# A change to a kernel

A Trainium2 kernel in raw Bass. Each change is traced through the code before it is run; then its result is given, and at the end why.

## The inputs

From the reference program:

~~~python
D_MODEL = 1024
BATCH = 1
SEQ = 1024
DEPTH = 1
ATTN_HEAD_DIM = 64
ATTN_WIDTH = D_MODEL // 2
ATTN_HEADS = ATTN_WIDTH // ATTN_HEAD_DIM
DILATION_PATTERNS = ((128, 1), (512, 4), (2048, 16))
ATTN_BLOCK = 128
REL_BUCKETS = 32
REL_MAX_DISTANCE = 2048
HGRN_HEAD_DIM = 128
HGRN_WIDTH = D_MODEL - ATTN_WIDTH
HGRN_HEADS = HGRN_WIDTH // HGRN_HEAD_DIM
HGRN_CHUNK = 64
MIX_WIDTH = ATTN_WIDTH + HGRN_WIDTH
IN_SPLITS = (ATTN_WIDTH, 2 * ATTN_WIDTH, 3 * ATTN_WIDTH,
             3 * ATTN_WIDTH + HGRN_WIDTH, 3 * ATTN_WIDTH + 2 * HGRN_WIDTH,
             3 * ATTN_WIDTH + 3 * HGRN_WIDTH)
IN_PROJ_WIDTH = 3 * ATTN_WIDTH + 4 * HGRN_WIDTH
N_EXPERTS = 32
TOP_K = 4
D_EXPERT = D_MODEL
SWIGLU_LIMIT = 7.0
SWIGLU_ALPHA = 1.702
EXPERT_BLOCK = 128
RMS_EPS = 1e-5
kernel_name = 'hybrid_dilated_attn_hgrn2_moe_block'
_drawn_inputs = setup_inputs
def setup_inputs(seed: int = 0) -> dict:
    key = jax.random.key(seed)
    ks = jax.random.split(key, 16)
    f32 = jnp.float32
    def nrm(k, shape, scale):
        return jax.random.normal(k, shape, f32) * scale
    return {
        'x': nrm(ks[0], (BATCH, SEQ, D_MODEL), 1.0),
        'norm_mix_w': 1.0 + nrm(ks[1], (DEPTH, D_MODEL), 0.02),
        'w_in': nrm(ks[2], (DEPTH, D_MODEL, IN_PROJ_WIDTH), D_MODEL ** -0.5),
        'rel_bias': nrm(ks[3], (REL_BUCKETS, ATTN_HEADS), 0.5),
        'hgrn_lb_logits': nrm(ks[4], (DEPTH + 1, HGRN_WIDTH), 1.0),
        'hgrn_norm_w': 1.0 + nrm(ks[5], (DEPTH, HGRN_HEAD_DIM), 0.02),
        'w_out': nrm(ks[6], (DEPTH, MIX_WIDTH, D_MODEL), MIX_WIDTH ** -0.5),
        'norm_ffn_w': 1.0 + nrm(ks[7], (DEPTH, D_MODEL), 0.02),
        'router_w': nrm(ks[8], (DEPTH, D_MODEL, N_EXPERTS), D_MODEL ** -0.5),
        'router_b': nrm(ks[9], (DEPTH, N_EXPERTS), 0.01),
        'w_gate_up': nrm(ks[10], (DEPTH, N_EXPERTS, D_MODEL, 2 * D_EXPERT), D_MODEL ** -0.5),
        'b_gate_up': nrm(ks[11], (DEPTH, N_EXPERTS, 2 * D_EXPERT), 0.01),
        'w_down': nrm(ks[12], (DEPTH, N_EXPERTS, D_EXPERT, D_MODEL), D_EXPERT ** -0.5),
        'b_down': nrm(ks[13], (DEPTH, N_EXPERTS, D_MODEL), 0.01),
        'final_norm_w': 1.0 + nrm(ks[14], (D_MODEL,), 0.02),
    }
def setup_inputs(seed=0):
    import zlib
    import numpy as np
    out = dict(_drawn_inputs(seed))
    spreads = {}
    factors = {'b_gate_up': 8.0, 'b_down': 8.0, 'final_norm_w': 2.878}
    for name, (base, spread) in spreads.items():
        noise = np.random.default_rng([zlib.crc32(name.encode()), seed]).standard_normal(out[name].shape)
        drawn = base * np.exp(spread * noise) if base else spread * noise
        out[name] = __import__('jax').numpy.asarray(drawn.astype(out[name].dtype))
    for name, factor in factors.items():
        out[name] = (out[name] * factor).astype(out[name].dtype)
    return out
~~~

## The kernel

This version passes the check below. Parts that the changes do not touch are left out, as marked.

~~~python
from contextlib import ExitStack
import numpy as np
import concourse.bass as bass
from concourse import mybir
F32 = mybir.dt.float32
F16 = mybir.dt.float16
I32 = mybir.dt.int32
U32 = mybir.dt.uint32
U8 = mybir.dt.uint8
ALU = mybir.AluOpType
ACT = mybir.ActivationFunctionType
AX_X = mybir.AxisListType.X
P = 128
S = 1024
D = 1024
TT = S // P
KD = D // P
AH, HD = 8, 64
GH_N = 4
NEXP, TOPK = 32, 4
# ... lines 21 to 23 left out
NEG = -1e30
LEVELS = 7
# ... lines 26 to 39 stand in the diff
COLUMN = {"qa": 0, "ka": 512, "va": 1024, "qh": 1536, "fh": 2048, "ih": 2560, "gh": 3072}
CHUNKS = [(kind, part) for part in range(2) for kind in ("fh", "qh", "ih", "gh")]
CHUNKS += [(kind, part) for kind in ("ka", "qa", "va") for part in range(2)]
HGRN_FROM, HGRN_END = 8, 48
GROUPS = 4 * len(CHUNKS)
# ... lines 45 to 51 stand in the diff
        same = (i[:, None] // (2 * h)) == (i[None, :] // (2 * h))
        masks[:, level] = same & ((i[:, None] // h) % 2 == 0) & ((i[None, :] // h) % 2 == 1)
    dist = S - 1 - np.arange(LROW)
    n = np.maximum(dist, 0)
    exact = BUCKETS // 2
    large = exact + (np.log(np.maximum(n, 1) / exact) / np.log(MAX_DISTANCE / exact)
                     * (BUCKETS - exact)).astype(np.int32)
    bucket = np.where(n < exact, n, np.minimum(large, BUCKETS - 1))
    times = sum(((dist >= 0) & (dist % d == 0) & (dist // d <= w // d)).astype(np.int64) for w, d in PATTERNS)
# ... lines 61 to 67 stand in the diff
    ids[..., 2] = 4 * tok
    pad = np.zeros((TABLE, COLS), np.int32)
    pad[:, 0] = S + np.arange(TABLE) % CAP
    pad[:, 2] = 4 * pad[:, 0]
    pad = pad.reshape(P, TABLE_P)
# ... lines 73 to 84 stand in the diff
        def sem(name):
            return ctx.enter_context(nc.semaphore(name))
        ctx.enter_context(nc.allow_non_contiguous_dma(reason="small per-partition vectors"))
        RX = sb("RX", [P, 8192])
        RW = sb("RW", [P, 4096])
        RP = sb("RP", [P, 28672])
        RT = sb("RT", [P, 8704])
        RQ = sb("RQ", [P, 512])
        xnT = RX[:, :].bitcast(F16).rearrange("p (m k s) -> p m k s", m=2, k=KD)
# ... lines 94 to 111 left out
        QS = halves_of(words("gh"), "p (f two s) -> p f two s", f=4, two=2)
# ... lines 113 to 122 left out
        DE = [RT[:, 1024:2048], RT[:, 2048:3072]]
        X = [RT[:, 3072:4096], RT[:, 4096:5120]]
        KT = RT[:, 5120:6144]
        QD = RT[:, 6144:7168]
        A = RT[:, 7168:8192]
# ... lines 128 to 143 left out
        def two(ap):
            return ap.bitcast(F16).rearrange("p (m k s) -> p m k s", m=2, k=KD)
        xT, actT = two(RT[:, 0:1280]), two(RT[:, 1280:2560])
        oT = RT[:, 2560:3840].rearrange("p (k s) -> p k s", k=KD)
        xg, xgr = RT[:, 3840:4864], RT[:, 4864:5120]
        xgh = xg.bitcast(F16).rearrange("p (m n) -> p m n", m=2)
        xgrh = xgr.bitcast(F16)
        xT_rest = RT[:, 0:1280].bitcast(F16).rearrange("p (g c s) -> p g c s", g=4, c=4)[:, :, :, P:CAP]
        og, og2 = RT[:, 5888:6912], RT[0:32, 6912:7936]
        gate, up, sig, actf = ([RW[:, at + 320 * b:at + 320 * b + 320].rearrange("p (f s) -> p f s", f=2) for b in range(2)]
# ... lines 154 to 160 stand in the diff
        hnw = sb("hnw", [P, 1])
        lbl = sb("lbl", [P, 2, GH_N])
        lb, omlb, lbt = sb("lb", [P, GH_N]), sb("omlb", [P, GH_N]), sb("lbt", [P, 4, GH_N])
        rw = sb("rw", [P, KD, NEXP])
# ... lines 165 to 171 stand in the diff
        dl, hss, hrs = sb("dl", [P, TT]), sb("hss", [P, TT]), sb("hrs", [P, TT])
# ... lines 173 to 179 stand in the diff
        vals = RQ[:, 3 * P:3 * P + 64].rearrange("p (t v) -> p t v", t=TT)
        idx = RQ[:, 3 * P + 64:4 * P].bitcast(U32).rearrange("p (t v) -> p t v", t=TT)
        idxf = sb("idxf", [P, TT, 8])
        rkk = sb("rkk", [P, TOPK, TT])
        slots = sb("slots", [P, TT * TOPK], I32)
        gts, gsum = sb("gts", [P, TT, TOPK]), sb("gsum", [P, TT])
        icol = sb("icol", [P, 3])
# ... lines 187 to 192 stand in the diff
        PS = ctx.enter_context(nc.psum_tensor("PS", [P, 8, 512], F32))
        turned = [PS[:, 6 + m, :].bitcast(F16).rearrange("p (k s) -> p k s", k=KD) for m in range(2)]
        turned_rest = PS[:, 0, 0:256].bitcast(F16)
        def pair(n):
            return PS[:, 2 * n:2 * n + 2, :].rearrange("p b n -> p (b n)")
        lrow_dram = nc.dram_tensor("lrow_dram", [AH, LROW], F32)
        shifted_dram = nc.dram_tensor("shifted_dram", [AH, P, LROW], F32)
        xn_dram = nc.dram_tensor("xn_dram", [S, D], F32)
        table = nc.dram_tensor("table", [TABLE, COLS], I32)
# ... lines 202 to 209 left out
        ones_set, xg_set = sem("ones_set"), sem("xg_set")
# ... lines 211 to 227 left out
        gexp_in, gexp, mask_ready, rank_done = sem("gexp_in"), sem("gexp"), sem("mask_ready"), sem("rank_done")
        slots_ready, icol_ready, items_mm, items_ready = (sem(n) for n in ("slots_ready", "icol_ready", "items_mm", "items_ready"))
        table_pad, table_in = sem("table_pad"), sem("table_in")
# ... lines 231 to 234 left out
        tok_in, xg_in, x_act, x_dve, o_rows = (sem(n) for n in ("tok_in", "xg_in", "x_act", "x_dve", "o_rows"))
        x_turned, o_turned, part_ready = sem("x_turned"), sem("o_turned"), sem("part_ready")
        pairs_in, place_copied = sem("pairs_in"), sem("place_copied")
# ... lines 238 to 247 stand in the diff
            SCHEDULE.append(("group", g))
            if HGRN_FROM <= g < HGRN_END:
# ... lines 250 to 265 left out
        def load_w_in(sp, n):
            kind, part = CHUNKS[n // 4]
            at = COLUMN[kind] + 256 * part
            rows = w_in[0, 2 * P * (n % 4):2 * P * (n % 4 + 1), at:at + 256]
# ... lines 270 to 280 left out
        def attention_half(g, m):
            kind, part = CHUNKS[g // 4]
            bank = proj_bank(g)
# ... lines 284 to 296 left out
        def _(sp):
# ... lines 298 to 326 left out
            for f in range(4):
                for b in range(2):
                    rows = slice(HD * b, HD * b + HD)
                    for m in range(2):
                        half = slice(HD * m, HD * m + HD)
                        sp.dma_start(QS[half, f, b, :], QA[rows, m, f, :]).then_inc(stack_in[f], 16)
                        sp.dma_start(KH[half, f, b, :], KA[rows, 0, f, :]).then_inc(stack_in[f], 16)
                        sp.dma_start(KL[half, f, b, :], KA[rows, 1, f, :]).then_inc(stack_in[f], 16)
            sp.wait_ge(proj_done, GROUPS)
            sp.wait_ge(shifted_out, 16 * AH)
            for h in range(AH):
                if h >= 2:
                    sp.wait_ge(att_m, 8 * (h - 1))
                sp.dma_start(BT[h % 2], bass.AP(shifted_dram, h * P * LROW + P - 1, [[LROW - 1, P], [1, S]])).then_inc(bt_in[h % 2], 16)
                if h == 0:
                    sp.wait_ge(proj_out, GROUPS)
                    sp.dma_start(w2b, norm_ffn_w[0].partition_broadcast(P)).then_inc(w2b_in, 16)
# ... lines 344 to 346 left out
                    sp.dma_start(wraw[k % 2], w_out[0, P * k:P * (k + 1), :]).then_inc(wraw_in[k % 2], 16)
            sp.wait_ge(pv_done, ITEMS_A)
# ... lines 349 to 354 stand in the diff
            for t in range(TT):
                sp.wait_ge(xn2_lo, t + 1)
                sp.dma_start(xn_dram[t * P:(t + 1) * P, :], xn2h[t % 2]).then_inc(xn2_out[t % 2], 16)
                sp.dma_start(h_dram[t * P:(t + 1) * P, :], H[:, t, :]).then_inc(h_out, 16)
            sp.wait_ge(items_ready, 3)
            n = sp.value_load(items[0:1, 2, 0:1], min_val=NEXP, max_val=MAX_ITEMS)
            with sp.Fori(0, n) as i:
                now = sp.value_load(items[0:1, 1, bass.ds(i, 1)], min_val=0, max_val=NEXP - 1)
# ... lines 363 to 370 left out
            sp.dma_start(wfb, final_norm_w.partition_broadcast(P)).then_inc(wfb_in, 16)
            sp.wait_ge(y_out, 32 * n)
# ... lines 373 to 375 left out
        def _(pool):
            for dst_ap, src in (
# ... lines 378 to 393 stand in the diff
            pool.tensor_tensor(ident16[:, :], ident[:, :], ident[:, :], ALU.mult).then_inc(ones_set, 1)
# ... lines 395 to 399 left out
            pool.memset(zero[:, :], 0).then_inc(o_rows, 1)
            pool.memset(xg, 0.0).then_inc(xg_set, 1)
            pool.memset(xgr, 0.0).then_inc(xg_set, 1)
# ... lines 403 to 423 stand in the diff
                pool.tensor_tensor(to[:, 0:1], src[:, 0:1], zero[0:n, :], ALU.add).then_inc(done, 1)
                pool.tensor_tensor(to[:, 1:2].bitcast(F32), src[:, 1:2].bitcast(F32), zero[0:n, :].bitcast(F32), ALU.add).then_inc(done, 1)
            def load_tokens(at):
                pool.dma_start(tok[:, :], table[bass.ds(at, P), 0:2]).then_inc(tok_in, 16)
# ... lines 428 to 468 stand in the diff
            def win_hi_part(n):
# ... lines 470 to 495 left out
            def evacuate(g):
                for n in quarters_at(g):
                    win_hi_part(n)
                kind, part = CHUNKS[g // 4]
                act.wait_ge(proj_done, g + 1)
                bank = proj_bank(g)
                if kind in ("qa", "ka", "va"):
                    to, src = attention_half(g, 0)
                elif kind in ("fh", "qh"):
                    half, ft = divmod(g % 4, 2)
                    to, src = by_feature(kind)[:, 2 * part + ft, 512 * half:512 * half + 512], bank
                else:
                    t = 2 * (g % 4)
                    to = by_token(kind)[:, t:t + 2, 256 * part:256 * part + 256]
# ... lines 510 to 580 left out
            def xn2_hi_part(t):
# ... lines 582 to 584 left out
                act.activation(xn2h[t % 2].bitcast(F16)[:, 0:D], xn2[t % 2], ACT.Copy).then_inc(xn2_hi, 1)
            for t in range(TT):
# ... lines 587 to 592 left out
                if t >= 1:
                    xn2_hi_part(t - 1)
# ... lines 595 to 602 stand in the diff
                    if q == 0:
                        act.wait_ge(w_load[c % 3], 32 * i + 16 * (c // 3) + 16)
                        if 3 <= c <= 6:
                            act.wait_ge(gu_done, 8 * i + 2 * c - 4)
                        if c == 7:
                            act.wait_ge(dn_done, 4 * i + 2)
                    act.activation(to[:, 0, 2 * q:2 * q + 2, :], src[:, 2 * q:2 * q + 2, :], ACT.Copy, scale=WS).then_inc(hi_done, 1)
            def put_x(turned_before):
                act.wait_ge(x_turned, turned_before + 1)
# ... lines 612 to 620 stand in the diff
                act.activation(warm[:, :], lane[:, :], ACT.Sigmoid).then_inc(warmed, 1)
                act.wait_ge(warmed, i + 1)
# ... lines 623 to 629 left out
                def put_o(q):
                    act.wait_ge(dn_done, 4 * i + q + 1)
                    for f in range(2):
                        act.activation(oT[:, 2 * q + f, :], PS[:, 4 + q % 2, CAP * f:CAP * (f + 1)], ACT.Identity,
                                       bias=bcur[:, 16 + 2 * q + f:17 + 2 * q + f], scale=1.0 / WS).then_inc(dn_free, 1)
# ... lines 635 to 684 left out
        def _(dve):
            steps = [0]
            def link(ins):
                steps[0] += 1
                ins.then_inc(dve_step, 1)
                dve.wait_ge(dve_step, steps[0])
            def win_lo_part(n):
                dve.wait_ge(win_hi, n + 1)
                q, to = n % 4, win[n // 4 % 2]
# ... lines 694 to 736 left out
            def scaled(hd, m):
# ... lines 738 to 743 left out
                if m < LEVELS:
# ... lines 745 to 749 left out
                    dve.tensor_tensor(xr, er, qr, ALU.mult).then_inc(h_x, 1)
                elif m == 7:
                    dve.tensor_tensor(X[1], DE[1], FH[:, hd, :], ALU.mult).then_inc(h_x, 1)
                else:
                    dve.wait_ge(h_e, 10 * hd + 10)
                    dve.tensor_tensor(QD, DE[0], QH[:, hd, :], ALU.mult).then_inc(h_x, 1)
            def head_start(hd):
# ... lines 757 to 759 left out
                dve.tensor_scalar(FH[:, hd, :], FH[:, hd, :], -1.0, 1.0, ALU.mult, ALU.add).then_inc(h_k, 1)
                for b in range(TT):
                    ins = dve.tensor_tensor_scan(Cb[:, b, :], ones[:, :], DE[0][:, b * P:(b + 1) * P], 0.0, ALU.mult, ALU.add)
                ins.then_inc(h_d, 1)
# ... lines 764 to 766 left out
                scaled(hd, 0)
            def step(s):
# ... lines 769 to 775 stand in the diff
                    if j + 1 <= 7:
                        difference(hd, j + 1)
# ... lines 778 to 780 left out
                if j <= 7:
                    dve.wait_ge(h_step, s + 1)
                    to = A.rearrange("p (b t) -> p b t", b=TT)
                    src = pair(s % 2).rearrange("p (b t) -> p b t", b=TT)
                    if j == 0:
                        ins = dve.tensor_tensor(to, src, ident[:, :].unsqueeze(1).to_broadcast([P, TT, P]), ALU.mult)
                    else:
                        dve.wait_ge(h_dve_out, 10 * hd + j)
                        ins = dve.copy_predicated(to, masks[:, j - 1, :].unsqueeze(1).to_broadcast([P, TT, P]), src)
                    ins.then_inc(h_dve_out, 1)
# ... lines 791 to 795 left out
                if j == 9:
# ... lines 797 to 801 left out
                    for b in range(1, TT - 1):
                        ins = dve.scalar_tensor_tensor(sa[:, b + 1, :], sa[:, b, :], dl[:, b:b + 1], su[:, b, :], ALU.mult, ALU.add)
# ... lines 804 to 815 left out
            def attention_lo(g):
# ... lines 817 to 819 left out
                to, _ = attention_half(g, 1)
                if kind == "va":
                    dve.scalar_tensor_tensor(to[:, 0], src[:, 0], proj_scale(kind), hi[:, 0], ALU.mult, ALU.subtract)
                    to, src, hi = to[:, 1], src[:, 1], hi[:, 1]
# ... lines 824 to 902 left out
            for t in range(TT):
                dve.wait_ge(op_done, t + 1)
                dve.scalar_tensor_tensor(H[:, t, :], pair(t % 2), 1.0 / WS, H[:, t, :], ALU.mult, ALU.add).then_inc(h_done, 1)
# ... lines 906 to 915 left out
            for t in range(TT):
                link(dve.max(vals[:, t, :], lg[:, t, :]))
                link(dve.max_index(idx[:, t, :], vals[:, t, :], lg[:, t, :]))
            link(dve.tensor_copy(idxf[:, :, :], idx[:, :, :]))
            dve.tensor_tensor(gts[:, :, :], vals[:, :, 0:TOPK], vals[:, :, 0:1].to_broadcast([P, TT, TOPK]),
                              ALU.subtract).then_inc(gexp_in, 1)
            for k in range(TOPK):
                link(dve.tensor_tensor(oh[:, k], experts[:, :].unsqueeze(1).to_broadcast([P, TT, NEXP]),
# ... lines 924 to 967 stand in the diff
                    dve.wait_ge(hi_done, 24 * i + 4 * c + q + 1)
                    dve.scalar_tensor_tensor(to[:, 1, 2 * q:2 * q + 2, :], src[:, 2 * q:2 * q + 2, :], WS,
                                             to[:, 0, 2 * q:2 * q + 2, :], ALU.mult, ALU.subtract).then_inc(lo_done, 1)
            def put_x(turned_before):
                dve.wait_ge(x_turned, turned_before + 2)
# ... lines 973 to 981 stand in the diff
            with dve.Fori(0, n) as i:
                e = dve.value_load(items[0:1, 1, bass.ds(i, 1)], min_val=0, max_val=NEXP - 1)
                dve.wait_ge(dn_free, 8 * i + 1)
                dve.tensor_copy(bcur[:, :], biasT[:, :, bass.ds(e, 1)].rearrange("p f a -> p (f a)")).then_inc(bcur_ready, 1)
                dve.wait_ge(bcur_ready, 2 * i + 1)
                dve.tensor_scalar(bcur[:, 8:16], bcur[:, 8:16], WS, None, ALU.add).then_inc(bcur_ready, 1)
                dve.wait_ge(bcur_ready, 2 * i + 2)
                def gates(half, b):
                    dve.wait_ge(gu_done, 8 * i + 4 * half + b + 1)
                    for f in range(2):
                        k = 4 * half + 2 * b + f
                        ins = dve.tensor_scalar(gate[b][:, f, :], PS[:, b, CAP * f:CAP * (f + 1)], bcur[:, k:k + 1], WS * LIMIT,
                                                ALU.add, ALU.min)
                    ins.then_inc(gu_free, 1)
                def product(half, b):
                    dve.wait_ge(sig_ready, 4 * i + 2 * half + b + 1)
                    dve.wait_ge(gu_free, 8 * i + 4 * half + b + 1)
                    dve.scalar_tensor_tensor(sig[b], gate[b], 1.0 / (WS * WS), sig[b], ALU.mult, ALU.mult).then_inc(prod_ready, 1)
                def ups(half, b):
                    dve.wait_ge(gu_done, 8 * i + 4 * half + b + 3)
                    for f in range(2):
                        k = 8 + 4 * half + 2 * b + f
                        ins = dve.tensor_scalar(up[b][:, f, :], PS[:, 2 + b, CAP * f:CAP * (f + 1)], bcur[:, k:k + 1],
# ... lines 1005 to 1052 left out
        def _(pe):
            def turn_bias():
                pe.wait_ge(consts_in, 16 * N_CONST)
                pe.wait_ge(xnT_ready, 7)
                for f in range(24):
                    rows = bgu_rows if f < 16 else bdn_rows
# ... lines 1059 to 1158 left out
            def scores(a):
# ... lines 1160 to 1166 left out
                for at in range(0, w, 512):
                    end = min(w, at + 512)
                    to, q = pair(a % 2)[:, at:end], QS[:, f, b, n * P:(n + 1) * P]
# ... lines 1170 to 1181 left out
            def values(a):
# ... lines 1183 to 1187 left out
                to = PS[:, 6 + quad % 2, P * (a % 4):P * (a % 4 + 1)]
# ... lines 1189 to 1238 left out
            def logits(t):
                pe.wait_ge(xn2T_ready, t + 1)
                for k in range(KD):
                    mm = pe.matmul(PS[:, 6, NEXP * t:NEXP * (t + 1)], xn2T[t % 2][:, P * k:P * (k + 1)], rw[:, k, :],
                                   start=(k == 0), stop=(k == KD - 1))
                mm.then_inc(lg_done, 1)
            for t in range(TT + 2):
                if t < TT:
                    out_rows(t)
                if t >= 2:
# ... lines 1249 to 1266 stand in the diff
                        mm = pe.transpose(turned[m][:, k, :], xgh[:, m, P * k:P * (k + 1)], ident16[:, :])
                    mm.then_inc(x_turned, 1)
                for c in range(4):
                    mm = pe.transpose(turned_rest[:, P * c:P * (c + 1)], xgrh[:, P * c:P * (c + 1)], ident16[:, :])
                mm.then_inc(x_turned, 1)
            def three(to, w, cols, moving, tiles=range(KD)):
                for k in tiles:
                    for m, (a, b) in enumerate(((0, 0), (0, 1), (1, 0))):
# ... lines 1275 to 1284 stand in the diff
                    pe.wait_ge(hi_done, 24 * i + 4 * c + 4)
                    pe.wait_ge(lo_done, 24 * i + 4 * c + 4)
# ... lines 1287 to 1289 left out
                    if c == 1:
                        pe.wait_ge(o_rows, 4 * i + 1)
# ... lines 1292 to 1299 left out
                pe.wait_ge(xg_in, 32 * i + 64)
# ... lines 1301 to 1354 left out
~~~

## The check

Each version is built for the chip and then run in the instruction-level simulator with its race detector on. The run must end, and the outputs must be finite and agree with the reference within bounds. A version can fail by a data race, a semaphore race, a deadlock, NaN or inf, wrong values, a read of memory that it has not written, or a refusal by the build. The simulator fills memory that was never written with NaN and refuses most reads of bytes that still belong to an earlier tile.

## Change 1, to the kernel above

~~~diff
--- before.py
+++ after.py
@@ -26,14 +26,17 @@
 STEPS = LEVELS + 5
 LROW = S + P
 CAP = 160
-ROUNDS = -(-S // CAP)
-STRIDE = ROUNDS * CAP
+OVER = 160
+ROUNDS = -(-(S - CAP) // OVER)
+STRIDE = CAP + OVER * (ROUNDS - 1) + CAP
 PAD_ROW = NEXP * STRIDE
 TABLE = -(-(PAD_ROW + CAP) // P) * P
 COLS = 4
 TABLE_P = TABLE * COLS // P
 PAIRS = NEXP * ROUNDS
-MAX_ITEMS = NEXP + S * TOPK // CAP
+MAX_ITEMS = NEXP + S * TOPK // OVER
+FIRST_ITEMS = 2
+MARK = 2000.0
 LIMIT, ALPHA = 7.0, 1.702
 WS = 1024.0
 PSCALE = 16384.0
@@ -45,7 +48,7 @@
 def constant_arrays():
     i = np.arange(P)
     ident = np.eye(P, dtype=np.float32)
-    before = (i[:, None] < i[None, :]).astype(np.float32)
+    before = (i[:, None] < i[None, :]).astype(np.float16)
     masks = np.zeros((P, LEVELS, P), np.float32)
     for level in range(LEVELS):
         h = 64 >> level
@@ -61,7 +64,14 @@
     onehot = ((bucket[None] == np.arange(BUCKETS)[:, None]) & (times > 0)[None]).astype(np.float32)
     log_times = np.where(times > 0, np.log(np.maximum(times, 1)), NEG).astype(np.float32)
     e, r = np.arange(PAIRS) // ROUNDS, np.arange(PAIRS) % ROUNDS
-    pairs = np.stack([np.where(r > 0, CAP * r + 0.5, -0.5), (np.arange(PAIRS) - PAIRS) * CAP, e]).astype(np.float32)
+    pairs = np.stack([OVER * r + 0.5, e * STRIDE - PAD_ROW + OVER * r, e]).astype(np.float32)
+    key = NEXP - 1.0 - np.arange(NEXP)
+    key[0:FIRST_ITEMS] += 2.0 ** (18 - np.arange(FIRST_ITEMS))
+    rows = np.concatenate([MARK + np.arange(P), np.tile(MARK + np.arange(P, CAP), 4), key, np.arange(NEXP) * STRIDE - PAD_ROW]).astype(np.float32)
+    misc = np.zeros((P, 4), np.float32)
+    misc[:, 0], misc[:, 1] = i, i // 32
+    misc[0:NEXP, 2] = key
+    token = (np.arange(TT)[None] * P + i[:, None]).astype(np.float16)
     ids = np.zeros((P, TT, TOPK, COLS), np.int32)
     tok = np.arange(TT)[None, :, None] * P + i[:, None, None]
     ids[..., 0] = tok
@@ -73,12 +83,12 @@
     return {
         "c_ident": ident, "c_before": before, "c_masks": masks.reshape(P, LEVELS * P),
         "c_onehot": onehot, "c_times": log_times[None], "c_pairs": pairs.reshape(1, 3 * PAIRS),
-        "c_lane": i[:, None].astype(np.float32), "c_experts": np.arange(NEXP, dtype=np.float32)[None],
+        "c_misc": misc, "c_rows": rows[None], "c_token": token, "c_experts": np.arange(NEXP, dtype=np.float32)[None],
         "c_ids": ids.reshape(P, -1), "c_pad": pad, "c_quart": (i[:, None] // 32).astype(np.int32),
     }
 def build(nc, x, norm_mix_w, w_in, rel_bias, hgrn_lb_logits, hgrn_norm_w, w_out, norm_ffn_w, router_w,
           router_b, w_gate_up, b_gate_up, w_down, b_down, final_norm_w, c_ident, c_before, c_masks,
-          c_onehot, c_times, c_pairs, c_lane, c_experts, c_ids, c_pad, c_quart, out):
+          c_onehot, c_times, c_pairs, c_misc, c_rows, c_token, c_experts, c_ids, c_pad, c_quart, out):
     with ExitStack() as ctx:
         def sb(name, shape, dt=F32):
             return ctx.enter_context(nc.sbuf_tensor(name, shape, dt))
@@ -154,7 +164,9 @@
                                for at in (0, 640, 1280, 1920))
         last = RP[:, region["qa"]:region["qa"] + 4096]
         osq, wfb, ot = last[:, 0:1024], last[:, 1024:2048], [last[:, 2048:3072], last[:, 3072:4096]]
-        ident, before, ones = sb("ident", [P, P]), sb("before", [P, P]), sb("ones", [P, P])
+        ident, ones = sb("ident", [P, P]), sb("ones", [P, P])
+        before16, ones16 = sb("before16", [P, P], F16), sb("ones16", [P, P], F16)
+        token16 = sb("token16", [P, TT], F16)
         ident16, warm = sb("ident16", [P, P], F16), sb("warm", [P, 1])
         masks = sb("masks", [P, LEVELS, P], U8)
         relb = sb("relb", [BUCKETS, AH])
@@ -165,7 +177,10 @@
         rb = sb("rb", [P, NEXP])
         biasT = sb("biasT", [P, 24, NEXP])
         pairs = RT[:, 3072:3072 + 3 * PAIRS].rearrange("p (a b) -> p a b", a=3)
-        lane = sb("lane", [P, 1])
+        misc = sb("misc", [P, 4])
+        lane, fourth = misc[:, 0:1], misc[:, 1:2]
+        slot_row, key_row, first_row = RT[:, 5120:5376], RT[:, 5376:5408], RT[:, 5408:5440]
+        rows_c = RT[:, 5120:5440]
         experts = sb("experts", [P, NEXP])
         ids = sb("ids", [P, TT * TOPK, COLS], I32)
         ss, rs = sb("ss", [P, TT]), sb("rs", [P, TT])
@@ -173,7 +188,13 @@
         am, az = sb("am", [P, 8 * AH]), sb("az", [P, 8 * AH])
         def spare(at, n):
             return RT[:, at:at + n]
-        lg, mask, macc, rk = (spare(2048 + 256 * c, 256).rearrange("p (t e) -> p t e", t=TT) for c in range(4))
+        lg, mask = (spare(2048 + 256 * c, 256).rearrange("p (t e) -> p t e", t=TT) for c in range(2))
+        rk = spare(2560, 288).rearrange("p (t e) -> p t e", t=TT + 1)
+        mask16 = spare(2848, 128).bitcast(F16).rearrange("p (t e) -> p t e", t=TT)
+        found = [RW[:, 1024 + 1024 * b:2048 + 1024 * b].bitcast(F16).rearrange("p (t s) -> p t s", t=TT) for b in range(FIRST_ITEMS)]
+        wanted = spare(2976, 16).rearrange("p (t e) -> p t e", e=FIRST_ITEMS)
+        keys, over, first_of, first_v = (spare(5440 + 32 * c, NEXP) for c in range(4))
+        smaller, keyc, isum = spare(5568, 16).bitcast(F16), spare(5584, 1), spare(5585, 4)
         flags, posn, picked = (spare(7936 + PAIRS * c, PAIRS) for c in range(3))
         oh = hsq.rearrange("p (k t e) -> p k t e", k=TOPK, t=TT)
         items = RQ[0:1, 0:3 * P].bitcast(I32).rearrange("p (a b) -> p a b", a=3)
@@ -187,6 +208,7 @@
         bcur = sb("bcur", [P, 24])
         tok, tok2 = sb("tok", [P, 2], I32), sb("tok2", [32, 2], I32)
         tokr, part, quart = sb("tokr", [P, 1], I32), sb("part", [P, 1], I32), sb("quart", [P, 1], I32)
+        found_tok, found_part = sb("found_tok", [P, FIRST_ITEMS], I32), sb("found_part", [P, FIRST_ITEMS], I32)
         dst, dst2 = sb("dst", [P, 2], I32), sb("dst2", [32, 2], I32)
         place, place2 = sb("place", [P, 2], I32), sb("place2", [32, 2], I32)
         zero, idle = sb("zero", [P, 1], I32), sb("idle", [P, 2], I32)
@@ -238,10 +260,12 @@
         dn_done, dn_free, bcur_ready, dst_copied, y_out = (sem(n) for n in ("dn_done", "dn_free", "bcur_ready", "dst_copied", "y_out"))
         dve_step, act_step, pool_step = sem("dve_step"), sem("act_step"), sem("pool_step")
         y_in = [sem(f"y_in{t}") for t in range(TT)]
+        rows_in, picks, picked_mm, idx_ready = sem("rows_in"), sem("picks"), sem("picked_mm"), sem("idx_ready")
+        col_done, smaller_ready, order_done = sem("col_done"), sem("smaller_ready"), sem("order_done")
         h_out, pad_out, ids_ready = sem("h_out"), sem("pad_out"), sem("ids_ready")
         oss_done, o_ready = sem("oss_done"), sem("o_ready")
         o_out = [sem(f"o_out{b}") for b in range(2)]
-        N_CONST = 15
+        N_CONST = 16
         X2 = x[0]
         SCHEDULE, spread = [], HGRN_END - HGRN_FROM
         for g in range(GROUPS):
@@ -349,6 +373,7 @@
             sp.dma_start(H, X2.rearrange("(t p) d -> p t d", p=P)).then_inc(h_in, 16)
             sp.wait_ge(h_dve_out, 10 * GH_N)
             sp.dma_start(RT[:, 3072:3072 + 3 * PAIRS], c_pairs[0, :].partition_broadcast(P)).then_inc(pairs_in, 16)
+            sp.dma_start(rows_c, c_rows[0, :].partition_broadcast(P)).then_inc(rows_in, 16)
             sp.wait_ge(tr_done, len(PIECES))
             for c in range(3):
                 load_expert_chunk(sp, 0, c)
@@ -378,16 +403,17 @@
                 (bgu_rows, b_gate_up[0]), (bdn_rows, b_down[0]),
                 (onehot, c_onehot), (ltimes, c_times[0, :].partition_broadcast(AH)), (relb[:, :], rel_bias),
                 (lbl[:, :, :], hgrn_lb_logits.rearrange("l (h p) -> p l h", p=P)), (masks_f, c_masks),
-                (hnw[:, :], hgrn_norm_w[0].rearrange("(p a) -> p a", a=1)), (before[:, :], c_before),
+                (hnw[:, :], hgrn_norm_w[0].rearrange("(p a) -> p a", a=1)), (before16[:, :], c_before),
                 (rw[:, :, :], router_w[0].rearrange("(k p) e -> p k e", p=P)),
                 (rb[:, :], router_b[0].partition_broadcast(P)),
-                (lane[:, :], c_lane),
+                (misc[:, :], c_misc), (token16[:, :], c_token),
                 (experts[:, :], c_experts[0, :].partition_broadcast(P)),
                 (ids[:, :, :].rearrange("p a b -> p (a b)"), c_ids), (quart[:, :], c_quart),
             ):
                 pool.dma_start(dst_ap, src).then_inc(consts_in, 16)
             pool.dma_start(table[:, :].rearrange("(p r) c -> p (r c)", p=P), c_pad).then_inc(table_pad, 16)
             pool.memset(ones[:, :], 1.0).then_inc(ones_set, 1)
+            pool.memset(ones16[:, :], 1.0).then_inc(ones_set, 1)
             pool.wait_ge(ident_in, 16)
             pool.wait_ge(consts_in, 16 * N_CONST)
             pool.tensor_copy(masks[:, :, :].rearrange("p l t -> p (l t)"), masks_f).then_inc(ones_set, 1)
@@ -403,21 +429,8 @@
             pool.wait_ge(xg_set, 2)
             pool.dma_start(h_dram[S:S + P, :], xg).then_inc(pad_out, 16)
             pool.dma_start(h_dram[S + P:S + CAP, :].rearrange("r (g n) -> (r g) n", g=4), xgr).then_inc(pad_out, 16)
-            pool.wait_ge(ids_ready, 1)
-            for n in range(TT * TOPK):
-                if n % TT == 0:
-                    pool.wait_ge(slots_ready, n // TT + 1)
-                j = TOPK * (n % TT) + n // TT
-                pool.indirect_dma_start(
-                    table[:, :], bass.IndirectOffsetOnAxis(ap=slots[:, j:j + 1], axis=0),
-                    ids[:, j, :], None, bounds_check=PAD_ROW - 1, oob_is_err=False).then_inc(table_in, 16)
-            pool.wait_ge(table_in, 16 * TT * TOPK)
             for b in range(2):
                 pool.wait_ge(xn2_out[b], 16 * TT // 2)
-            pool.wait_ge(items_ready, 3)
-            pool.wait_ge(pad_out, 32)
-            pool.wait_ge(h_out, 16 * TT)
-            pool.wait_ge(o_rows, 1)
             last_row, last_place, last_part = pool.to_reg(S - 1), pool.to_reg(S + CAP - 1), pool.to_reg(4 * S - 1)
             def copy_entries(to, src, done):
                 n = src.shape[0]
@@ -428,41 +441,69 @@
                 pool.dma_start(tok2[:, :], table[bass.ds(at + P, 32), 0:2]).then_inc(tok_in, 16)
                 for g in range(4):
                     pool.dma_start(tokr[32 * g:32 * g + 32, :], table[bass.ds(at + P, 32), 2:3]).then_inc(tok_in, 16)
-            def gather():
-                pool.indirect_dma_start(xg, None, xn_dram[:, :], bass.IndirectOffsetOnAxis(ap=tok[:, 0:1], axis=0),
+            def gather(rows, quarters):
+                pool.indirect_dma_start(xg, None, xn_dram[:, :], bass.IndirectOffsetOnAxis(ap=rows, axis=0),
                                         bounds_check=last_row, oob_is_err=False).then_inc(xg_in, 16)
                 pool.indirect_dma_start(xgr, None, xn_dram[:, :].rearrange("s (g n) -> (s g) n", g=4),
-                                        bass.IndirectOffsetOnAxis(ap=part[:, 0:1], axis=0),
+                                        bass.IndirectOffsetOnAxis(ap=quarters, axis=0),
                                         bounds_check=last_part, oob_is_err=False).then_inc(xg_in, 16)
-            load_tokens(pool.value_load(items[0:1, 0, 0:1], min_val=0, max_val=PAD_ROW))
-            pool.wait_ge(tok_in, 96)
-            pool.tensor_tensor(part[:, :], tokr[:, :], quart[:, :], ALU.add).then_inc(part_ready, 1)
-            pool.wait_ge(part_ready, 1)
-            gather()
-            n = pool.value_load(items[0:1, 2, 0:1], min_val=NEXP, max_val=MAX_ITEMS)
-            with pool.Fori(0, n) as i:
-                at = pool.value_load(items[0:1, 0, bass.ds(i + 1, 1)], min_val=0, max_val=PAD_ROW)
-                copy_entries(place, tok, place_copied)
-                copy_entries(place2, tok2, place_copied)
-                pool.wait_ge(place_copied, 4 * i + 4)
-                pool.wait_ge(xg_in, 32 * i + 32)
-                load_tokens(at)
-                pool.wait_ge(tok_in, 96 * i + 192)
-                pool.tensor_tensor(part[:, :], tokr[:, :], quart[:, :], ALU.add).then_inc(part_ready, 1)
-                pool.wait_ge(part_ready, i + 2)
-                pool.wait_ge(x_turned, 3 * i + 3)
-                pool.tensor_tensor(idle[:, 0:1], zero[:, :], zero[:, :], ALU.add)
-                gather()
-                pool.wait_ge(y_out, 32 * i)
-                copy_entries(dst, place, dst_copied)
-                copy_entries(dst2, place2, dst_copied)
-                pool.wait_ge(dst_copied, 4 * i + 4)
+            def fill_table(entries):
+                for n in entries:
+                    if n % TT == 0:
+                        pool.wait_ge(slots_ready, n // TT + 1)
+                    j = TOPK * (n % TT) + n // TT
+                    pool.indirect_dma_start(
+                        table[:, :], bass.IndirectOffsetOnAxis(ap=slots[:, j:j + 1], axis=0),
+                        ids[:, j, :], None, bounds_check=PAD_ROW - 1, oob_is_err=False).then_inc(table_in, 16)
+            def add_rows(i):
                 pool.wait_ge(o_rows, 4 * i + 5)
                 pool.tensor_tensor(idle[:, 1:2], zero[:, :], zero[:, :], ALU.add)
                 pool.indirect_dma_start(h_dram[:, :], bass.IndirectOffsetOnAxis(ap=dst[:, 0:1], axis=0), og, None,
                                         bounds_check=last_place, oob_is_err=True, compute_op=ALU.add).then_inc(y_out, 16)
                 pool.indirect_dma_start(h_dram[:, :], bass.IndirectOffsetOnAxis(ap=dst2[:, 0:1], axis=0), og2, None,
                                         bounds_check=last_place, oob_is_err=True, compute_op=ALU.add).then_inc(y_out, 16)
+            pool.wait_ge(idx_ready, 2)
+            gather(found_tok[:, 0:1], found_part[:, 0:1])
+            pool.wait_ge(ids_ready, 1)
+            fill_table(range(0, 8))
+            pool.wait_ge(idx_ready, 4)
+            pool.wait_ge(x_turned, 3)
+            gather(found_tok[:, 1:2], found_part[:, 1:2])
+            fill_table(range(8, TT * TOPK))
+            pool.wait_ge(table_in, 16 * TT * TOPK)
+            pool.wait_ge(o_rows, 1)
+            pool.dma_start(tok[:, :], table[0:P, 0:2]).then_inc(tok_in, 16)
+            pool.dma_start(tok2[:, :], table[P:CAP, 0:2]).then_inc(tok_in, 16)
+            pool.wait_ge(tok_in, 32)
+            copy_entries(dst, tok, dst_copied)
+            copy_entries(dst2, tok2, dst_copied)
+            pool.wait_ge(dst_copied, 4)
+            pool.dma_start(tok[:, :], table[STRIDE:STRIDE + P, 0:2]).then_inc(tok_in, 16)
+            pool.dma_start(tok2[:, :], table[STRIDE + P:STRIDE + CAP, 0:2]).then_inc(tok_in, 16)
+            pool.wait_ge(pad_out, 32)
+            pool.wait_ge(h_out, 16 * TT)
+            add_rows(0)
+            pool.wait_ge(tok_in, 64)
+            pool.wait_ge(items_ready, 3)
+            n = pool.value_load(items[0:1, 2, 0:1], min_val=NEXP, max_val=MAX_ITEMS)
+            with pool.Fori(1, n) as i:
+                at = pool.value_load(items[0:1, 0, bass.ds(i + 1, 1)], min_val=0, max_val=PAD_ROW)
+                copy_entries(place, tok, place_copied)
+                copy_entries(place2, tok2, place_copied)
+                pool.wait_ge(place_copied, 4 * i)
+                pool.wait_ge(xg_in, 32 * i + 32)
+                load_tokens(at)
+                pool.wait_ge(tok_in, 96 * i + 64)
+                pool.tensor_tensor(part[:, :], tokr[:, :], quart[:, :], ALU.add).then_inc(part_ready, 1)
+                pool.wait_ge(part_ready, i)
+                pool.wait_ge(x_turned, 3 * i + 3)
+                pool.tensor_tensor(idle[:, 0:1], zero[:, :], zero[:, :], ALU.add)
+                gather(tok[:, 0:1], part[:, 0:1])
+                pool.wait_ge(y_out, 32 * i)
+                copy_entries(dst, place, dst_copied)
+                copy_entries(dst2, place2, dst_copied)
+                pool.wait_ge(dst_copied, 4 * i + 4)
+                add_rows(i)
             pool.wait_ge(xg_in, 32 * n + 32)
         @block.scalar
         def _(act):
@@ -595,8 +636,6 @@
                     put_xn2T(t - 1)
             xn2_hi_part(TT - 1)
             put_xn2T(TT - 1)
-            act.wait_ge(gexp_in, 1)
-            act.activation(gts[:, :, :], gts[:, :, :], ACT.Exp).then_inc(gexp, 1)
             def halve(i, c, quarters=range(4)):
                 to, src = halved[c % 3], fresh[c % 3]
                 for q in quarters:
@@ -612,9 +651,12 @@
                 act.activation(xT[:, 0, :, 0:P], turned[0], ACT.Copy).then_inc(x_act, 1)
             act.wait_ge(op_done, TT)
             halve(0, 0)
-            halve(0, 1)
+            act.wait_ge(gexp_in, 1)
+            act.activation(gts[:, :, :], gts[:, :, :], ACT.Exp).then_inc(gexp, 1)
+            halve(0, 1, (0, 1))
+            put_x(0)
+            halve(0, 1, (2, 3))
             act.wait_ge(items_ready, 3)
-            put_x(0)
             act.wait_ge(dn_free, 1)
             n = act.value_load(items[0:1, 2, 0:1], min_val=NEXP, max_val=MAX_ITEMS)
             with act.Fori(0, n) as i:
@@ -769,7 +811,7 @@
                 hd, j = divmod(s, STEPS)
                 if s == 0:
                     dve.wait_ge(proj_out, 8)
-                    dve.wait_ge(ones_set, 2)
+                    dve.wait_ge(ones_set, 3)
                     head_start(0)
                 if 1 <= j <= 7:
                     dve.wait_ge(h_x, 9 * hd + j)
@@ -924,44 +966,30 @@
                                        idxf[:, :, k:k + 1].to_broadcast([P, TT, NEXP]), ALU.is_equal))
             link(dve.tensor_tensor(mask[:, :, :], oh[:, 0], oh[:, 1], ALU.add))
             link(dve.tensor_tensor(mask[:, :, :], mask[:, :, :], oh[:, 2], ALU.add))
-            link(dve.tensor_tensor(mask[:, :, :], mask[:, :, :], oh[:, 3], ALU.add))
-            link(dve.tensor_copy(macc[:, 0, :], mask[:, 0, :]))
-            for t in range(1, TT):
-                ins = dve.tensor_tensor(macc[:, t, :], macc[:, t - 1, :], mask[:, t, :], ALU.add)
-                if t < TT - 1:
-                    link(ins)
-            ins.then_inc(mask_ready, 1)
+            dve.tensor_tensor(mask16, mask[:, :, :], oh[:, 3], ALU.add).then_inc(mask_ready, 1)
             dve.wait_ge(gexp, 1)
             link(dve.tensor_reduce(gsum[:, :], gts[:, :, :], AX_X, ALU.add))
             link(dve.reciprocal(gsum[:, :], gsum[:, :]))
             dve.tensor_tensor(ids[:, :, 1].bitcast(F32).rearrange("p (t k) -> p t k", k=TOPK), gts[:, :, :],
                               gsum[:, :].unsqueeze(2).to_broadcast([P, TT, TOPK]), ALU.mult).then_inc(ids_ready, 1)
             dve.wait_ge(rank_done, 1)
-            link(dve.tensor_copy(rk[:, :, :], PS[:, 7, 0:TT * NEXP].rearrange("p (t e) -> p t e", t=TT)))
-            for k in range(TOPK):
-                link(dve.tensor_tensor(oh[:, k], oh[:, k], rk[:, :, :], ALU.mult))
+            link(dve.tensor_copy(rk, PS[:, 7, 0:(TT + 1) * NEXP].rearrange("p (t e) -> p t e", t=TT + 1)))
+            dve.wait_ge(rows_in, 16)
+            dve.wait_ge(mask_ready, 1)
+            link(dve.scalar_tensor_tensor(wanted, mask16[:, :, 0:FIRST_ITEMS], MARK, rk[:, 0:TT, 0:FIRST_ITEMS], ALU.mult, ALU.add))
+            for b in range(FIRST_ITEMS):
+                dve.tensor_tensor(found[b], slot_row.unsqueeze(1).to_broadcast([P, TT, 2 * P]),
+                                  wanted[:, :, b:b + 1].to_broadcast([P, TT, 2 * P]), ALU.is_equal).then_inc(picks, 1)
+            def first_tokens(b):
+                dve.wait_ge(picked_mm, b + 1)
+                bank = PS[:, 5 - 2 * b, :]
+                dve.tensor_copy(found_tok[:, b:b + 1], bank[:, 0:1]).then_inc(idx_ready, 1)
+                dve.scalar_tensor_tensor(found_part[:, b:b + 1], bank[:, 1:2], 4.0, fourth, ALU.mult, ALU.add).then_inc(idx_ready, 1)
+            def slots_for(k):
+                link(dve.tensor_tensor(oh[:, k], oh[:, k], rk[:, 0:TT, :], ALU.mult))
                 link(dve.tensor_reduce(rkk[:, k, :], oh[:, k], AX_X, ALU.add))
                 dve.scalar_tensor_tensor(slots[:, :].rearrange("p (t k) -> p t k", k=TOPK)[:, :, k], idxf[:, :, k], float(STRIDE),
                                          rkk[:, k, :], ALU.mult, ALU.add).then_inc(slots_ready, 1)
-            counts = PS[:, 7, TT * NEXP:TT * NEXP + NEXP]
-            fl = flags[:, :].rearrange("p (e r) -> p e r", r=ROUNDS)
-            link(dve.tensor_copy(rk[:, 0, :], counts))
-            dve.wait_ge(pairs_in, 16)
-            link(dve.tensor_tensor(fl, rk[:, 0, :].unsqueeze(2).to_broadcast([P, NEXP, ROUNDS]),
-                                   pairs[:, 0, :].rearrange("p (e r) -> p e r", r=ROUNDS), ALU.is_gt))
-            link(dve.memset(picked[:, :], 1.0))
-            link(dve.tensor_tensor_scan(posn[:, :], picked[:, :], flags[:, :], 0.0, ALU.mult, ALU.add))
-            link(dve.tensor_copy(icol[:, 2:3], posn[:, PAIRS - 1:PAIRS]))
-            link(dve.tensor_tensor(posn[:, :], posn[:, :], flags[:, :], ALU.subtract))
-            link(dve.scalar_tensor_tensor(flags[:, :], posn[:, :], lane[:, 0:1], flags[:, :], ALU.is_equal, ALU.mult))
-            for c in range(2):
-                link(dve.tensor_tensor(picked[:, :], flags[:, :], pairs[:, 1 + c, :], ALU.mult))
-                link(dve.tensor_reduce(icol[:, c:c + 1], picked[:, :], AX_X, ALU.add))
-            dve.tensor_scalar(icol[:, 0:1], icol[:, 0:1], float(PAD_ROW), None, ALU.add).then_inc(icol_ready, 1)
-            dve.wait_ge(items_mm, 1)
-            for c in range(3):
-                dve.tensor_copy(items[0:1, c, :], PS[0:1, 7, P * c:P * (c + 1)]).then_inc(items_ready, 1)
-            dve.memset(gsum[:, :], 0.0).then_inc(dn_free, 1)
             def halve(i, c, quarters=range(4)):
                 to, src = halved[c % 3], fresh[c % 3]
                 for q in quarters:
@@ -973,9 +1001,44 @@
                 dve.tensor_copy(xT[:, 1, :, 0:P], turned[1]).then_inc(x_dve, 1)
                 dve.wait_ge(x_turned, turned_before + 3)
                 dve.tensor_copy(xT_rest, turned_rest.rearrange("p (c g s) -> p g c s", c=4, g=4)).then_inc(x_dve, 1)
-            halve(0, 0)
+            first_tokens(0)
+            slots_for(0)
+            counts = rk[:, TT, :]
+            link(dve.scalar_tensor_tensor(keys, counts, float(NEXP), key_row, ALU.mult, ALU.add))
+            dve.wait_ge(col_done, 1)
+            link(dve.scalar_tensor_tensor(keyc[0:NEXP, :], PS[0:NEXP, 4, 0:1], float(NEXP), misc[0:NEXP, 2:3], ALU.mult, ALU.add))
+            dve.tensor_scalar(smaller[0:NEXP, :], keys[0:NEXP, :], keyc[0:NEXP, 0:1], None, ALU.is_lt).then_inc(smaller_ready, 1)
+            halve(0, 0, (0, 1))
+            dve.wait_ge(pairs_in, 16)
+            link(dve.memset(picked[:, :], 1.0))
+            link(dve.tensor_scalar(over, counts, -float(CAP), None, ALU.add))
+            link(dve.tensor_tensor(flags[:, :].rearrange("p (e r) -> p e r", r=ROUNDS),
+                                   over.unsqueeze(2).to_broadcast([P, NEXP, ROUNDS]),
+                                   pairs[:, 0, :].rearrange("p (e r) -> p e r", r=ROUNDS), ALU.is_gt))
+            link(dve.tensor_tensor_scan(posn[:, :], picked[:, :], flags[:, :], float(NEXP), ALU.mult, ALU.add))
+            link(dve.tensor_copy(icol[:, 2:3], posn[:, PAIRS - 1:PAIRS]))
+            link(dve.tensor_tensor(posn[:, :], posn[:, :], flags[:, :], ALU.subtract))
+            link(dve.scalar_tensor_tensor(flags[:, :], posn[:, :], lane, flags[:, :], ALU.is_equal, ALU.mult))
+            link(dve.tensor_scalar(pairs[:, 1, :], pairs[:, 1, :], float(CAP), None, ALU.add))
+            first_tokens(1)
+            dve.wait_ge(order_done, 1)
+            link(dve.tensor_scalar(first_of, PS[:, 4, NEXP:2 * NEXP], lane, None, ALU.is_equal))
+            for c, row in enumerate((first_row, experts[:, :])):
+                link(dve.tensor_tensor(picked[:, :], flags[:, :], pairs[:, 1 + c, :], ALU.mult))
+                link(dve.tensor_reduce(icol[:, c:c + 1], picked[:, :], AX_X, ALU.add))
+                link(dve.tensor_tensor(first_v, first_of, row, ALU.mult))
+                link(dve.tensor_reduce(isum[:, c:c + 1], first_v, AX_X, ALU.add))
+            link(dve.tensor_tensor(icol[:, 0:2], icol[:, 0:2], isum[:, 0:2], ALU.add))
+            dve.tensor_scalar(icol[:, 0:1], icol[:, 0:1], float(PAD_ROW), None, ALU.add).then_inc(icol_ready, 1)
+            halve(0, 0, (2, 3))
+            dve.wait_ge(items_mm, 1)
+            for c in range(3):
+                dve.tensor_copy(items[0:1, c, :], PS[0:1, 4, P * c:P * (c + 1)]).then_inc(items_ready, 1)
+            dve.memset(gsum[:, :], 0.0).then_inc(dn_free, 1)
+            put_x(0)
+            for k in range(1, TOPK):
+                slots_for(k)
             halve(0, 1)
-            put_x(0)
             dve.wait_ge(items_ready, 3)
             dve.wait_ge(bias_copied, 1)
             n = dve.value_load(items[0:1, 2, 0:1], min_val=NEXP, max_val=MAX_ITEMS)
@@ -1249,18 +1312,30 @@
                     logits(t - 2)
                 if 1 <= t <= TT:
                     route(t - 1)
-            pe.wait_ge(ones_set, 1)
+            pe.wait_ge(ones_set, 4)
             pe.wait_ge(mask_ready, 1)
+            ranks = PS[:, 7, 0:(TT + 1) * NEXP].rearrange("p (t e) -> p t e", e=NEXP)
+            pe.matmul(ranks[:, 0, :], before16[:, :], mask16[:, 0, :], start=True, stop=True)
             for t in range(TT):
-                to = PS[:, 7, NEXP * t:NEXP * (t + 1)]
-                pe.matmul(to, before[:, :], mask[:, t, :], start=True, stop=(t == 0))
-                if t:
-                    pe.matmul(to, ones[:, :], macc[:, t - 1, :], start=False, stop=True)
-            pe.matmul(PS[:, 7, TT * NEXP:TT * NEXP + NEXP], ones[:, :], macc[:, TT - 1, :], start=True, stop=True).then_inc(rank_done, 1)
-            pe.wait_ge(icol_ready, 1)
-            for c in range(3):
-                mm = pe.matmul(PS[0:1, 7, P * c:P * (c + 1)], icol[:, c:c + 1], ident[:, :], start=True, stop=True)
-            mm.then_inc(items_mm, 1)
+                mm = pe.matmul(ranks[:, t + 1:TT + 1, :], ones16[:, :], mask16[:, t:t + 1, :].to_broadcast([P, TT - t, NEXP]),
+                               start=(t == 0), stop=(t == TT - 1))
+                if t == 0:
+                    pe.matmul(ranks[:, 1:TT, :], before16[:, :], mask16[:, 1:TT, :], start=False, stop=False)
+            mm.then_inc(rank_done, 1)
+            for t in range(TT):
+                mm = pe.matmul(PS[0:NEXP, 4, 0:1], mask16[:, t, :], ones16[:, 0:1], start=(t == 0), stop=(t == TT - 1))
+            mm.then_inc(col_done, 1)
+            for b in range(FIRST_ITEMS):
+                pe.wait_ge(picks, b + 1)
+                bank = PS[:, 5 - 2 * b, :]
+                for t in range(TT):
+                    pe.matmul(bank[:, 0:1], found[b][:, t, 0:P], token16[:, t:t + 1], start=(t == 0), stop=(t == TT - 1))
+                for t in range(TT):
+                    mm = pe.matmul(bank[:, 1:2], found[b][:, t, P:2 * P], token16[:, t:t + 1],
+                                   start=(t == 0), stop=(t == TT - 1))
+                mm.then_inc(picked_mm, 1)
+            pe.wait_ge(smaller_ready, 1)
+            pe.matmul(PS[:, 4, NEXP:2 * NEXP], ones16[0:NEXP, :], smaller[0:NEXP, :], start=True, stop=True).then_inc(order_done, 1)
             def turn_x():
                 for m in range(2):
                     for k in range(KD):
@@ -1275,10 +1350,13 @@
                         mm = pe.matmul(to, w[:, a, k, cols:cols + P], moving[:, b, k, :],
                                        start=(k == 0 and m == 0), stop=(k == KD - 1 and m == 2))
                 return mm
+            pe.wait_ge(xg_in, 32)
+            turn_x()
+            pe.wait_ge(icol_ready, 1)
+            for c in range(3):
+                mm = pe.matmul(PS[0:1, 4, P * c:P * (c + 1)], icol[:, c:c + 1], ident[:, :], start=True, stop=True)
+            mm.then_inc(items_mm, 1)
             pe.wait_ge(items_ready, 3)
-            pe.wait_ge(xg_in, 32)
-            pe.wait_ge(ones_set, 3)
-            turn_x()
             n = pe.value_load(items[0:1, 2, 0:1], min_val=NEXP, max_val=MAX_ITEMS)
             with pe.Fori(0, n) as i:
                 for c in range(4):
~~~

### Trace

1. The diff, hunk by hunk.
 - Constants: OVER=160, ROUNDS, STRIDE, MAX_ITEMS, FIRST_ITEMS=2, MARK=2000.
 - Constant arrays: `before` in fp16; new `pairs`, `key`, `rows`, `misc`, `token`.
 - SBUF: `before16`, `ones16`, `token16`, `misc`, `found_tok`, `found_part`. Views in RT are 2560 to 2992 and 5120 to 5589; `found` is RW 1024 to 3072.
 - Semaphores: seven new ones, and N_CONST 16.
 - SP: a load of `rows_c`.
 - Pool: `ones16` memset; early gathers from `found_tok`; table fill split; item 0 peeled, loop from 1; the `pad_out`, `h_out`, `items_ready` and `o_rows` waits move.
 - ACT: Exp and `put_x(0)` move among the `halve` calls.
 - DVE: `ones_set` 3, fp16 mask, picks, key ordering, item list, reordered tail.
 - PE: rank matmuls in bank 7, counts in bank 4, picks in banks 5 and 3, ordering in bank 4, earlier `turn_x`.

2. Constants. ROUNDS = ceil(864/160) = 6 and STRIDE = 160+800+160 = 1120, equal to the old 7*160. PAD_ROW = 35840, PAIRS = 192, MAX_ITEMS = 32+25 = 57. `pairs` takes RT 3072:3648, clear of `xg` at 3840. The last extra round starts at 160+800 = 960 and ends at 1120. The threshold `over > 160r+0.5` is met at r=0 from count 161. This closes.

3. Constant loads. The list gains `token16`, `misc` replaces `lane`, and `before16` replaces `before`: 15+1 = 16. Both fp16 arrays meet fp16 tiles. `ones_set` is raised by ones, ones16, masks and ident16: 4, and PE waits for 4. DVE waits for 3, which covers the mask copy. Added SBUF is under 100 bytes.

4. Ranks. `ranks[:, 0, :]` is a closed group. The t=0 matmul writes 1:9 with start and clears only bits, so slice 0 keeps its data. `before16` adds on 1:8; t=1 adds on 2:9, t=4 on 5:9, t=7 on 8:9. Slice t receives all earlier tiles plus its own prefix, and slice 8 the counts. Operands of 0 and 1 are exact in fp16.

5. Picks. `wanted` is 2000*mask + rank; an unmasked rank is at most 1023, so it never meets 2000 or more. `found[b]` is one-hot over tokens, and token numbers to 1023 are exact in fp16. Columns 128 to 255 give slot 128+p%32, and `fourth` is p//32, so `found_part` = 4*token+quarter. An empty slot gives token 0, a finite row, while its destination still comes from the table's pad entry. Values close.

6. Item order. Experts 0 and 1 get 2^18 and 2^17, beyond 32*1024+31, so they are items 0 and 1. `smaller[j, e] = key(e) < key(j)`; its sum over j is the descending position. Distinct low terms break ties. Extras start at position 32 by the scan's initial NEXP. Lanes past the end give 0+PAD_ROW. The 57 items fit in 128.

7. PSUM. Bank 7 is copied into `rk` by a linked DVE op before `picks`, and PE writes bank 7 in `turn_x` only after `picks`. Bank 5 is read after `picked_mm` 1 while PE writes bank 3. DVE reads bank 4 before `smaller_ready`; PE rewrites it after. The item matmuls into bank 4 follow `icol_ready`, after `first_of` was taken. No collision is found. Each new DVE op has at most one PSUM tensor input.

8. Does the new order deadlock? DVE's `first_tokens(0)` releases Pool's first gather (`idx_ready` 2), PE turns it, and Pool's second gather needs `idx_ready` 4 and `x_turned` 3. ACT reaches Exp after `halve(0, 0)`, which waits only on loaded weights. DVE waits `items_mm` after it has raised `icol_ready`. `slots_for(1..3)` follow `put_x(0)`, and Pool's fill waits for them. Item 0's output needs nothing from the Pool loop. It closes.

9. Pool counts. `tok_in`: 32, 64, then 96 per trip: i=1 gives 160 = 96+64, and i=2 gives 256. `place_copied` 4i, `part_ready` i and `dst_copied` 4i+4 (8 at i=1) agree. `xg_in`: two gathers give 64, and trip i=1 adds item 2 for 96. After n-1 trips it is 32n+32, the final wait. PE at i=0 waits for 64, the second gather.

10. RT and RW reuse. `rk`, `mask16`, `wanted` and `pairs` lie in `oT`; `put_o` writes there only after `dn_done`, which needs DVE's loop, after the last `slots_for`. `found` overlaps `sig` and `actf`; those follow DVE's gates, after `picked_mm` 2. `rows_c` covers part of `KT`; PE's last read of it, `hsq` and `xn2h` are in lines left out.

11. The removed waits. Which readers of `xg` precede the first gather? Pool issues `pool.dma_start(h_dram[S:S + P, :], xg).then_inc(pad_out, 16)` and the same from `xgr`: DMAs that read both buffers. Before the change, `pool.wait_ge(pad_out, 32)` stood ahead of `gather()`. Now the sequence is `xn2_out` waits, `pool.wait_ge(idx_ready, 2)`, `gather(found_tok[:, 0:1], found_part[:, 0:1])`, and later the second gather; `pool.wait_ge(pad_out, 32)` comes only before `add_rows(0)`.

12. Does another wait imply it? `xn2_out` comes from SP's store of `xn2h`, itself behind `xn2_lo`. `idx_ready` comes from DVE after `picked_mm`. No printed instruction of SP, DVE, ACT or PE waits on `pad_out`. `xg_set` orders the memsets only.

13. Does the queue order it? Both are Pool DMAs. The Trainium skill's DMA page (DMA: Bandwidth & Descriptors) says a later descriptor's completion implies that an earlier one has finished reading, but only within one queue of one SDMA engine, and that nothing orders DMAs across the 16 engines. Its advice for dependent DMAs is the completion semaphore. Whether the plain 128-partition copy and the indirect gather put a partition on the same engine is not worked out here. So the pad DMA's read of `xg` and the gather's write of it are not ordered by any semaphore. The loop guards such a hazard on `tok`: `pool.wait_ge(xg_in, 32 * i + 32)` stands before `load_tokens(at)`.

14. Effect. In time the pad copy would normally end long before the gather, so values would likely stay right; a detector that works from ordering, not elapsed time, reports write after read on `xg` and `xgr`. Whether the detector credits same-queue DMAs with that order is not settled by the lines.

15. Weighing. Arithmetic, counts, banks and the wait graph close. The one printed access left open is the first gather into `xg` and `xgr` against the pad stores. The forecast is a data race there; failing that, the version should pass, subject to the unseen RT and RW neighbours in step 10.

Verdict before the run: it fails with a data race (chance of passing: 42 in 100).

### Result

The version passed the check. It also gave the right result on a Trainium2 chip.

## Why change 1 passed

A near version was refused by the build:

~~~text
AssertionError: matmul: the stationary operand (lhsT) lowers to [[8192, 128], [0, 4], [1, 32]], which must be a [K, M] pattern with exactly one free dimension (got 3 dims including the partition dim); slice or rearrange lhsT so its free dims merge (the compiler back end: "RHS AP can only have one free dimension")
  line 1427, in kernel: build(nc, out=out, **args)
  line 1114, in build: @block.tensor
  line 1331, in _: mm = pe.matmul(bank[:, 1:2], found[b][:, t, P:CAP].unsqueeze(1).to_broadcast([P, 4, 32]), token16[:, t:t + 1],
~~~

From that version to this one (the hunks that bear on the fault; 7 others are left out):

~~~diff
--- before.py
+++ after.py
@@ -68,5 +68,5 @@
     key = NEXP - 1.0 - np.arange(NEXP)
     key[0:FIRST_ITEMS] += 2.0 ** (18 - np.arange(FIRST_ITEMS))
-    rows = np.concatenate([MARK + np.arange(CAP), key, np.arange(NEXP) * STRIDE - PAD_ROW]).astype(np.float32)
+    rows = np.concatenate([MARK + np.arange(P), np.tile(MARK + np.arange(P, CAP), 4), key, np.arange(NEXP) * STRIDE - PAD_ROW]).astype(np.float32)
     misc = np.zeros((P, 4), np.float32)
     misc[:, 0], misc[:, 1] = i, i // 32
@@ -180,6 +180,6 @@
         misc = sb("misc", [P, 4])
         lane, fourth = misc[:, 0:1], misc[:, 1:2]
-        slot_row, key_row, first_row = RT[:, 5120:5120 + CAP], RT[:, 5120 + CAP:5152 + CAP], RT[:, 5152 + CAP:5184 + CAP]
-        rows_c = RT[:, 5120:5184 + CAP]
+        slot_row, key_row, first_row = RT[:, 5120:5376], RT[:, 5376:5408], RT[:, 5408:5440]
+        rows_c = RT[:, 5120:5440]
         experts = sb("experts", [P, NEXP])
         ids = sb("ids", [P, TT * TOPK, COLS], I32)
@@ -192,9 +192,8 @@
         rk = spare(2560, 288).rearrange("p (t e) -> p t e", t=TT + 1)
         mask16 = spare(2848, 128).bitcast(F16).rearrange("p (t e) -> p t e", t=TT)
-        found = [RW[:, 1024 + 640 * b:1664 + 640 * b].bitcast(F16).rearrange("p (t s) -> p t s", t=TT) for b in range(FIRST_ITEMS)]
+        found = [RW[:, 1024 + 1024 * b:2048 + 1024 * b].bitcast(F16).rearrange("p (t s) -> p t s", t=TT) for b in range(FIRST_ITEMS)]
         wanted = spare(2976, 16).rearrange("p (t e) -> p t e", e=FIRST_ITEMS)
-        keys, place_of, over = (spare(5400 + 32 * c, NEXP) for c in range(3))
-        smaller, first_of, first_v = spare(5496, 16).bitcast(F16), spare(5512, NEXP), spare(5544, NEXP)
-        keyc, isum = spare(5576, 1), spare(5577, 4)
+        keys, over, first_of, first_v = (spare(5440 + 32 * c, NEXP) for c in range(4))
+        smaller, keyc, isum = spare(5568, 16).bitcast(F16), spare(5584, 1), spare(5585, 4)
         flags, posn, picked = (spare(7936 + PAIRS * c, PAIRS) for c in range(3))
         oh = hsq.rearrange("p (k t e) -> p k t e", k=TOPK, t=TT)
@@ -979,6 +979,6 @@
             link(dve.scalar_tensor_tensor(wanted, mask16[:, :, 0:FIRST_ITEMS], MARK, rk[:, 0:TT, 0:FIRST_ITEMS], ALU.mult, ALU.add))
             for b in range(FIRST_ITEMS):
-                dve.tensor_tensor(found[b], slot_row.unsqueeze(1).to_broadcast([P, TT, CAP]),
-                                  wanted[:, :, b:b + 1].to_broadcast([P, TT, CAP]), ALU.is_equal).then_inc(picks, 1)
+                dve.tensor_tensor(found[b], slot_row.unsqueeze(1).to_broadcast([P, TT, 2 * P]),
+                                  wanted[:, :, b:b + 1].to_broadcast([P, TT, 2 * P]), ALU.is_equal).then_inc(picks, 1)
             def first_tokens(b):
                 dve.wait_ge(picked_mm, b + 1)
@@ -1329,5 +1332,5 @@
                     pe.matmul(bank[:, 0:1], found[b][:, t, 0:P], token16[:, t:t + 1], start=(t == 0), stop=(t == TT - 1))
                 for t in range(TT):
-                    mm = pe.matmul(bank[:, 1:2], found[b][:, t, P:CAP].unsqueeze(1).to_broadcast([P, 4, 32]), token16[:, t:t + 1],
+                    mm = pe.matmul(bank[:, 1:2], found[b][:, t, P:2 * P], token16[:, t:t + 1],
                                    start=(t == 0), stop=(t == TT - 1))
                 mm.then_inc(picked_mm, 1)
~~~

The easiest place to break was the early pick of tokens for items 0 and 1. It needs slots 128 to 159 four times over, so that `found_part` lands on all 128 partitions. The near version formed them in the stationary operand with `found[b][:, t, P:CAP].unsqueeze(1).to_broadcast([P, 4, 32])`. That lowers to `[[8192, 128], [0, 4], [1, 32]]`, two free dimensions, and the build refused it. The rule that lhsT has exactly one free dimension comes from the message.

Here the repetition sits in the data: `np.tile(MARK + np.arange(P, CAP), 4)` makes `slot_row` 256 wide, and `found[b]` grows to 8*256 fp16, 1024 words. The slice `found[b][:, t, P:2 * P]` is one contiguous run of 128. Column 128+p matches slot 128+p%32, which `fourth` = p//32 completes. The broadcast of `mask16` in the rank matmuls is a moving operand, and this build accepted it.

The pad stores that read `xg` and `xgr` have no printed completion wait before the first gather. The simulator did not report that pair, likely because both are Pool DMAs that put each partition on the same SDMA engine. The Trainium skill's DMA page guarantees a finished earlier read only within one queue of one SDMA engine. The chip result was right, which does not prove an order.

The trace in hindsight. Steps 11 to 15 turned a missing `pad_out` wait into the forecast. Step 14 itself said that the detector's treatment of DMAs on one queue was not settled, yet step 15 ranked it as the expected failure. The stores are issued long before `pool.wait_ge(idx_ready, 2)`, and the skill's same-queue statement about reads favours the earlier read only where both DMAs use the same SDMA engine. The possible hazard was real enough to note but too weak to carry the forecast of a failure.

Step 5 checked the values of `found[b]` but never the form of `found[b][:, t, P:2 * P]` as lhsT, the point where the near version fell; its one contiguous free dimension is visible in the printed line.

Step 10 is incomplete: `found` at RW 1024 to 3072 also overlaps `up`, which starts at 640 and spans to 1280. DVE writes `up` in its loop, after its own wait for `picked_mm` 2, so this closes too. The other recounted sums, such as `tok_in` 96i+64 and `dst_copied` 4i+4, hold.

To carry over. When a change feeds a matmul's stationary operand from a slice or broadcast, write out its access pattern and confirm one free dimension; put a repetition that would add a second free dimension into the data. Where a removed wait leaves an earlier read and a later write by DMAs of one queue and on the same SDMA engines, record a risk rather than a sure detector report.
